# A change to a kernel

A Trainium2 kernel in raw Bass. Each change is traced through the code before it is run; then its result is given, and at the end why.

## The inputs

From the reference program:

~~~python
D_MODEL = 2048
BATCH = 1
SEQ = 256
DEPTH = 1
N_META = 16
CONV_W = D_MODEL // 2
N_CONV_GROUPS = 16
CONV_K = 3
RWKV_W = D_MODEL // 2
HEAD_N = 64
N_RWKV_HEADS = RWKV_W // HEAD_N
DECAY_LORA = 96
AAA_LORA = 96
GATE_LORA = 256
D_FF = 5632
FFN_K = 3
RMS_EPS = 1e-6
GN_EPS = 64e-5
DECAY_SCALE = math.exp(-0.5)
CONV_COLS = 3 * CONV_W
RWKV_COLS = 3 * RWKV_W + DECAY_LORA + AAA_LORA + GATE_LORA
IN_COLS = CONV_COLS + RWKV_COLS
N_MIXERS = 4
HEAD_DIM = 64
N_HEADS = D_MODEL // HEAD_DIM
N_KV_HEADS = N_HEADS // 4
GQA_GROUP = N_HEADS // N_KV_HEADS
WINDOW = 128
Q_BLOCK = 128
DIFF_HEADS = D_MODEL // (2 * HEAD_DIM)
DIFF_V_DIM = 2 * HEAD_DIM
HGRN_HEAD_DIM = 128
HGRN_HEADS = D_MODEL // HGRN_HEAD_DIM
HGRN_CHUNK = 64
IDX_HEADS = 16
IDX_DIM = 64
TOPK_MAX = 256
CONV_WIDTH = 3
NUM_BUCKETS = 32
MAX_DISTANCE = 128
N_SWA = len(range(0, DEPTH, N_MIXERS))
N_DIFF = len(range(1, DEPTH, N_MIXERS))
N_HGRN = len(range(2, DEPTH, N_MIXERS))
SWA_IN = sum(SWA_SPLITS)
def setup_inputs(seed=0):
    out = dict(first_inputs(seed))
    for name, value in second_inputs(seed + 1).items():
        if name != "x":
            out[name + "_2"] = value
    return out
def setup_inputs(seed=0):
    import zlib
    import numpy as np
    out = dict(_drawn_inputs(seed))
    spreads = {}
    factors = {'w_decay_up': 8.0, 'k_k': 7.489, 'ln_x_b': 3.223, 'swa_sinks_2': 5.346}
    for name, (base, spread) in spreads.items():
        noise = np.random.default_rng([zlib.crc32(name.encode()), seed]).standard_normal(out[name].shape)
        drawn = base * np.exp(spread * noise) if base else spread * noise
        out[name] = __import__('jax').numpy.asarray(drawn.astype(out[name].dtype))
    for name, factor in factors.items():
        out[name] = (out[name] * factor).astype(out[name].dtype)
    return out
~~~

## The kernel

This version passes the check below. Parts that the changes do not touch are left out, as marked.

~~~python
import math
from contextlib import ExitStack
import numpy as np
import concourse.bass as bass
from concourse import mybir
F32 = mybir.dt.float32
F32R = mybir.dt.float32r
ALU = mybir.AluOpType
ACT = mybir.ActivationFunctionType
P = 128
D = 2048
KT = D // P
SEQ = 256
N_META = 16
L = SEQ + N_META
D_FF = 5632
FT = D_FF // P
RW = D // 2
RT = RW // P
# ... lines 20 to 30 left out
TR = 12
PROJECTIONS = [("w_in", 13, 8), ("w_out", 4, 8), ("gate_up", 22, 8), ("down", 4, 22),
               ("in2", 6, 8), ("out2", 4, 8), ("up2", 22, 8), ("down2", 4, 22)]
FIRST, GROUPS, CHUNKS = {}, {}, {}
_n = 0
for _name, _g, _c in PROJECTIONS:
    FIRST[_name], GROUPS[_name], CHUNKS[_name] = _n, _g, _c
    _n += _g * _c
N_CHUNKS = _n
RING = 4
# ... lines 41 to 47 stand in the diff
    VEC[_name] = _n
    _n += _w
N_VEC = _n
C = 64
CHUNK_LENGTHS = [64, 64, 64, 64, 16]
LEVELS = [6, 6, 6, 6, 4]
SLOTS_OF = [["gram", "turn"] + [part + str(l) for l in range(1, LEVELS[c]) for part in "PJ"] + ["update", "output"]
            for c in range(len(CHUNK_LENGTHS))]
SLOTS_OF[-1] += ["var"]
SLOT = {}
for _c, _names in enumerate(SLOTS_OF):
    for _name in _names:
        SLOT[_c, _name] = len(SLOT)
# ... lines 61 to 66 left out
FIRST_FILL = 7 * 8
FILL, USED, ENDED = {}, {}, {}
_n = 0
for (_c, _name), _s in SLOT.items():
    _k = HALVES_OF[_c].get(_name, 0)
# ... lines 72 to 81 left out
WEAVE_FIRST = FIRST["in2"] + 24
# ... lines 83 to 91 left out
WOVEN_OUT = (_n - 48) // 2
# ... lines 93 to 103 left out
def program(nc, d):
    with ExitStack() as ctx:
        def sem(name):
            return ctx.enter_context(nc.semaphore(name))
        base = [0]
# ... lines 109 to 112 left out
                return s.enter_context(nc.sbuf_tensor(name, shape, dt))
        def persistent(name, shape, dt=F32):
            t = at(name, shape, dt, base[0])
            size = 4 * int(np.prod(shape[1:]))
            base[0] += -(-size // 32) * 32
            return t
        raw = persistent("raw", [P, RING, 2, 512])
        wh = persistent("wh", [P, RING, 2, 512], F32R)
        wl = persistent("wl", [P, RING, 2, 512], F32R)
        vec = persistent("vec", [P, N_VEC])
        ident = persistent("ident", [P, P])
        ones = persistent("ones", [P, P])
        bones = persistent("bones", [P, P])
        rstd = persistent("rstd", [P, L])
        rstd_post = persistent("rstd_post", [P, L])
        LENT = base[0] - 4 * L
        sq = persistent("sq", [P, 2, L])
        sq_sum = persistent("sq_sum", [P, L])
        sq_last = persistent("sq_last", [P, 4, L])
        root = at("root", [P, L], F32, base[0] - 4 * L)
        eps = persistent("eps", [P, 1])
        gn_eps = persistent("gn_eps", [P, 8])
        squares = persistent("squares", [P, 2, 4])
# ... lines 136 to 145 stand in the diff
        second = region("second", [P, 4, SEQ], 34816)
        z = region("z", [P, 28, L + 1], 52224)
        ych = region("ych", [P, RT, LG], 82816, F32R)
        ycl = region("ycl", [P, RT, LG], 91072, F32R)
        cum = region("cum", [P, RT, L], 99328)
        pe1 = region("pe1", [P, RT, C + 1], 108032)
# ... lines 152 to 196 left out
        mix = region("mix", [P, KT, LG], 116000)
# ... lines 198 to 202 left out
        act2 = region("act2", [P, FT, 2, SEQ], 73248, F32R)
        acth, actl = act2[:, :, 0], act2[:, :, 1]
        mixf = region("mixf", [P, KT, SEQ], 52224)
        ht = region("ht", [P, 2, D], 17408)
# ... lines 207 to 209 left out
        qf = region("qf", [P, KT, SEQ], 52224)
# ... lines 211 to 214 left out
        yy = region("yy", [P, KT, 2, SEQ], 113664, F32R)
# ... lines 216 to 222 left out
        for name, shape in (("sinks", [P, N_HEADS]), ("nsinks", [P, N_HEADS]), ("negmax", [P, 2, 2, 2]),
                            ("rowsum", [P, 2, 2, 2]), ("rdenom", [P, 2, 2, 2])):
            small.append(at(name, shape, F32, _o[0]))
            _o[0] += 4 * int(np.prod(shape[1:]))
        sinks, nsinks, negmax, rowsum, rdenom = small
        mix2 = region("mix2", [P, KT, SEQ], 52224)
# ... lines 229 to 235 stand in the diff
        bias_stored, bias_landed, erow_ready, sinks_landed = (sem("bias_stored"), sem("bias_landed"),
                                                              sem("erow_ready"), sem("sinks_landed"))
        bias_mm = sem("bias_mm")
        x_high, x_low, h_ready = sem("x_high"), sem("x_low"), sem("h_ready")
        sq_ready, sq_added = sem("sq_ready"), sem("sq_added")
        last_sq, gained, eps_ready = sem("last_sq"), sem("gained"), sem("eps_ready")
# ... lines 242 to 277 left out
            sem("nsinks_ready"), sem("sink_ready"), sem("s_ready"), sem("sc_ready"), sem("p_ready"), sem("sum_ready"),
            sem("pn_ready"))
        p_turned, pt_ready, o_done, o_high, o_low = (sem("p_turned"), sem("pt_ready"), sem("o_done"),
                                                     sem("o_high"), sem("o_low"))
        G0, n = {}, 0
        for name, groups, _ in PROJECTIONS:
            G0[name] = n
# ... lines 285 to 290 stand in the diff
        SUMS = [("w_in", L), ("w_out", LG), ("gate_up", LG), ("down", SEQ),
                ("in2", SEQ), ("out2", SEQ), ("up2", SEQ)]
        SUM = {name: s for s, (name, _) in enumerate(SUMS)}
        TOKENS = dict(SUMS)
        OUTPUTS = ("w_out", "down", "out2")
        POST_GAIN = {"w_out": "g_post_mix", "down": "g_post_ffn", "out2": "norm1"}
        WIDE = ("down", "out2")
        SQUARES = {name: KT - 2 if name in OUTPUTS else KT for name in SUM}
# ... lines 299 to 305 left out
        def x_halves(name):
            if name == "up2":
                return x2[:, :, 0], x2[:, :, 1]
            if name == "gate_up":
                return xh[:, :, TG:L], xl[:, :, TG:L]
            return xh, xl
# ... lines 312 to 316 left out
        XSPLIT = {"w_in": 0, "gate_up": 1, "in2": 2, "up2": 3}
# ... lines 318 to 342 left out
        HEAD_ROWS = [slice(0, HEAD), slice(HEAD, P)]
        block = ctx.enter_context(nc.Block())
        @block.sync
        def _(sp):
            def tiles_in(j):
                sp.dma_start(h[:, 2 * j:2 * j + 2, :], d["ht"][:, 2 * j:2 * j + 2, :]).then_inc(h_landed[j], 16)
            constants = [(ones, "ones", consts), (table, "table", consts), (onehot, "onehot", consts),
                         (maskrow, "maskrow", consts), (ident, "ident", consts), (bones, "bones", consts),
                         (aup, "aup", lora_landed), (wdu, "wdu", lora_landed), (reset, "reset", lora_landed),
                         (lmask, "lmask", lora_landed), (gmask, "gmask", lora_landed), (identc, "identc", lora_landed),
                         (center, "center", lora_landed)]
            for name, groups, chunks in PROJECTIONS:
                weights = d[name]
# ... lines 356 to 365 stand in the diff
                            continue
                        sp.dma_start(raw[:, j], weights[j]).then_inc(landed[j], 16)
                        tiles_in(j)
                    later = constants
                    for n in range(RING, 4 * RING):
                        sp.wait_ge(low_ready, n - RING + 1)
                        sp.dma_start(raw[:, n % RING], weights[n]).then_inc(landed[n % RING], 16)
                        if n < 2 * RING:
                            tiles_in(n)
                            continue
                        for dst, src, sem_of in later[0:2]:
# ... lines 377 to 383 stand in the diff
                        sp.wait_ge(low_ready, i * RING + (first + j - RING + 1))
                        sp.dma_start(raw[:, j], weights[i * RING + j]).then_inc(landed[j], 16)
            for x, (t, f0, f1) in enumerate(OUT_PARTS):
                sp.wait_ge(out_ready, x + 1)
                sp.dma_start(d["out"][:, t, f0:f1], ft[:, t, f0:f1]).then_inc(stored, 16)
            sp.wait_ge(stored, 16 * len(OUT_PARTS))
        @block.gpsimd
        def _(pool):
# ... lines 392 to 397 left out
            pool.memset(z[:, 2:4, 1:TR + 1], 0.0).then_inc(z_edge_zero, 1)
            pool.memset(z[:, 12:20, 1:TR + 1], 0.0).then_inc(z_edge_zero, 1)
            pool.wait_ge(eps_ready, 2)
            for s, (name, n) in enumerate(SUMS):
                q0 = SQ0[name]
                def add(k, slot):
                    pool.wait_ge(sq_ready, q0 + k + 1)
                    pool.wait_ge(sq_added, q0 + k)
                    pool.tensor_tensor(sq_sum[:, 0:n], sq_sum[:, 0:n], sq[:, slot, 0:n], ALU.add).then_inc(sq_added, 1)
# ... lines 407 to 442 left out
        def _(act):
            def high(n, slot):
                if not isinstance(n, int):
                    act.wait_ge(landed[slot], (n - slot) * (16 // RING) + 16)
                    act.wait_ge(chunk_used, n - (RING - 1))
                else:
                    act.wait_ge(landed[slot], 16 * (n // RING + 1))
                    if n >= RING:
                        act.wait_ge(chunk_used, n - RING + 1)
                act.activation(wh[:, slot], raw[:, slot], ACT.Copy).then_inc(high_ready, 1)
            def highs(first, count, slot=0):
                if isinstance(first, int):
                    count = clamp(first, count)
                for c in range(count):
                    high(first + c, (slot + c) % RING)
# ... lines 458 to 477 left out
            def x_tile(name, k, t0, gain):
                n = TOKENS[name]
                act.activation(x_halves(name)[0][:, k, 0:n], h[:, k, t0:t0 + n], ACT.Copy, scale=vcol(gain, k)).then_inc(x_high, 1)
                if FIRST[name]:
                    square(h[:, k, t0:t0 + n], SQ0[name] + k, n)
            def opening(name, tile):
                first = FIRST[name]
                for c in range(8):
# ... lines 486 to 488 left out
                    if c == 0 and first == 0:
                        act.wait_ge(half_landed, 16)
                        act.activation(wh[:, 0, 0], raw[:, 0, 0], ACT.Copy).then_inc(half_high, 1)
                    if c == 1 and first == 0:
                        act.activation(wh[:, 1, 1], raw[:, 1, 1], ACT.Copy).then_inc(high_ready, 1)
                    tile(2 * c + 1)
                    if first:
                        if c == 2:
                            highs(first + 5, 1, 1)
                        elif c > 2:
                            highs(first + 2 * c, 2, 2 * c % RING)
                        continue
                    if c == 0:
                        act.wait_ge(landed[0], 16)
                        act.activation(wh[:, 0, 1], raw[:, 0, 1], ACT.Copy).then_inc(high_ready, 1)
                        act.wait_ge(landed[1], 16)
                        act.activation(wh[:, 1, 0], raw[:, 1, 0], ACT.Copy).then_inc(half_high, 1)
                    elif c < 3:
# ... lines 507 to 513 left out
                else:
                    for k in range(KT):
# ... lines 516 to 520 left out
            def mix_group(name, g, src, n):
                if g == 3:
                    x = OUTPUTS.index(name)
                    for k in range(4):
                        if k < 3:
                            act.wait_ge(tile_done, 3 * x + k + 1)
                        else:
                            act.wait_ge(chunk_used, FIRST[name] + 4 * CHUNKS[name])
                        if k < 2:
                            square(ps[:, 4 + k, 0:n], SQ0[name] + KT - 4 + k, n)
# ... lines 531 to 533 left out
                if name in WIDE:
                    b = 4 * (g % 2)
                    act.wait_ge(chunk_used, FIRST[name] + (g + 1) * CHUNKS[name])
# ... lines 537 to 564 left out
                        highs(start + head, count - head, (start + head) % RING)
                    if g in stops:
                        evacuate(g)
                        stops[g]()
                evacuate(GROUPS[name] - 1)
            def more(first, count):
                slot = first % RING
# ... lines 572 to 582 stand in the diff
            opening("w_in", first_tile)
            highs(16, 4)
            act.wait_ge(erow_ready, 1)
            act.dma_start(scratch, erow[:]).then_inc(bias_stored, 16)
            act.wait_ge(vec_rest, 16)
            act.wait_ge(z_ready, 1)
            act.activation(z[:, 0, 1:L + 1], z[:, 0, 1:L + 1], ACT.Tanh).then_inc(pre_act, 1)
            act.activation(z[:, 2:4, 1:L + 1], z[:, 2:4, 1:L + 1], ACT.Sigmoid).then_inc(pre_act, 1)
            def rates(half):
                act.wait_ge(pre_pe, 1 + half)
                for f in range(4 * half, 4 * half + 4):
                    last = act.activation(b_[:, f], ps[:, 4 + f % 4, 0:L], ACT.Sigmoid, bias=vcol("a0", f))
                last.then_inc(pre_act, 1)
            def decay_rates(half):
                act.wait_ge(pre_pe, 3 + half)
                for f in range(4 * half, 4 * half + 4):
                    last = act.activation(sw[:, f], ps[:, f % 4, 0:L], ACT.Sigmoid, bias=vcol("w0", f))
# ... lines 600 to 702 left out
            act.dma_start(h[:], d["ht"]).then_inc(h_again, 16)
            plain("w_out", lambda g: mix_group("w_out", g, mix, LG), ahead=4, late=4)
            take_root("w_out")
            def residual_tile(name, k, t0, gain, base):
                act.wait_ge(h_ready, base + k + 1)
                x_tile(name, k, t0, gain)
            def feed_forward(name, block2):
# ... lines 710 to 719 left out
                def low_halves(p, half):
                    act.wait_ge(chunk_used, p * 16 + (first + 8 + 8 * half))
# ... lines 722 to 748 left out
            opening("gate_up", lambda k: residual_tile("gate_up", k, TG, "g_pre_ffn", 0))
# ... lines 750 to 755 left out
            act.wait_ge(x_high, 48)
# ... lines 757 to 759 left out
            act.wait_ge(chunk_used, FIRST["in2"] + 16)
# ... lines 761 to 807 left out
            act.wait_ge(chunk_used, FIRST["down2"])
            act.dma_start(gain[:], bass.AP(d["gain"].tensor, 0, [[0, P], [1, D]])).then_inc(gain_landed, 16)
            def rows_of_h(t):
                act.wait_ge(h_turned, t + 1)
                act.activation(ht[:, t], ps[:, 4:8, :].rearrange("p b n -> p (b n)"), ACT.Copy).then_inc(ht_ready, 1)
# ... lines 813 to 816 left out
            def squares_of_rows(g):
                if g < 3:
                    act.wait_ge(chunk_used, FIRST["down2"] + (g + 1) * CHUNKS["down2"])
# ... lines 820 to 825 left out
                for t in range(2):
                    if t == 0:
                        act.wait_ge(half_done, 1)
                    else:
                        act.wait_ge(chunk_used, N_CHUNKS)
# ... lines 831 to 839 left out
        def _(dve):
            steps = Count()
            def half_split(n, kk):
                dve.wait_ge((half_high, high_ready)[kk], n + 1)
                dve.tensor_tensor(wl[:, n, kk], raw[:, n, kk], wh[:, n, kk].bitcast(F32), ALU.subtract).then_inc((half_low, low_ready)[kk], 1)
            def low(n, slot):
                dve.wait_ge(high_ready, n + 1)
                dve.tensor_tensor(wl[:, slot], raw[:, slot], wh[:, slot].bitcast(F32), ALU.subtract).then_inc(low_ready, 1)
            def lows(first, count, slot=0):
                for c in range(count):
                    low(first + c, (slot + c) % RING)
            def clamp(first, count):
                return max(0, min(count, N_CHUNKS - first))
            def more(first, count):
                slot = first % RING
                with dve.Fori(0, count // RING) as i:
                    lows(i * RING + first, RING, slot)
                lows(first + count // RING * RING, count % RING, slot)
# ... lines 858 to 867 left out
            def x_low_tile(name, k, t0, gain):
                n = TOKENS[name]
                dve.wait_ge(x_high, 16 * XSPLIT[name] + k + 1)
# ... lines 871 to 873 left out
            def opening(name, pair):
                first = FIRST[name]
                for c in range(8):
                    pair(c)
                    if first:
                        if c == 2:
                            lows(first + 5, 1, 1)
                        elif c > 2:
# ... lines 882 to 886 left out
                    elif c < 3:
# ... lines 888 to 895 left out
            def plain(name, evacuate, skipped=0, stops={}, middles={}, ahead=0, late=0):
                first, per = FIRST[name], CHUNKS[name]
                for g in range(skipped, GROUPS[name]):
# ... lines 899 to 912 left out
                    elif g in middles:
# ... lines 914 to 919 left out
                        evacuate(g)
                        stops[g]()
                evacuate(GROUPS[name] - 1)
            def group_full(name, g):
                ahead = {("w_out", 0): 4, ("in2", 0): 6}.get((name, g), 0)
                dve.wait_ge(chunk_used, FIRST[name] + (g + 1) * CHUNKS[name] + ahead)
# ... lines 926 to 932 stand in the diff
                    x_low_tile("w_in", k, 0, "g_pre_mix")
                    if k == 0:
                        half_split(0, 0)
                    if k == 2:
                        half_split(1, 1)
            opening("w_in", first_pair)
            def z_read(g):
                group_full("w_in", g)
                b = 4 * (g % 2)
                if g == 0:
                    dve.wait_ge(z_edge_zero, 3)
                    dve.tensor_tensor(z[:, 0:2, 1:L + 1], ps[:, 0:2, 0:L], over(rstd[:, 0:L], 2), ALU.mult)
                    dve.tensor_tensor(z[:, 2:4, TR + 1:L + 1], ps[:, 2:4, TR:L], over(rstd[:, TR:L], 2),
                                      ALU.mult).then_inc(group_read, 1)
                    return
                if g in (3, 4):
                    dve.tensor_tensor(z[:, 4 * g:4 * g + 4, TR + 1:L + 1], ps[:, b:b + 4, 0:L - TR], over(rstd[:, TR:L], 4),
# ... lines 950 to 957 left out
            def z_shift(g):
# ... lines 959 to 964 left out
                for k in range(4 * g, 4 * g + 4):
                    last = dve.scalar_tensor_tensor(z[:, k, 1:L + 1], zd[:, k % 4], vcol("mu", k), z[:, k, 1:L + 1],
# ... lines 967 to 983 left out
            def decay_sums():
                dve.wait_ge(lora_landed, 16 * 7)
# ... lines 986 to 1017 left out
            dve.wait_ge(consts, 16 * 6)
# ... lines 1019 to 1027 left out
            dve.wait_ge(vec_rest, 16)
# ... lines 1029 to 1064 left out
            def conv_read(s):
# ... lines 1066 to 1069 left out
                dve.wait_ge(chunk_used, 8 * (g + 1))
# ... lines 1071 to 1087 left out
            def conv_rest(s):
                for age in range(4):
# ... lines 1090 to 1097 left out
                    elif part == 1 and age == 1:
                        dve.wait_ge(dve_step, conv_step[0])
                        for j in range(4):
                            last = dve.tensor_scalar(cc[:, j], cg[:, j, 0:LG], vcol("conv_w", 4 * half + j), None, ALU.mult)
                        last.then_inc(dve_step, 1)
                        conv_step[0] = steps.add()
                    elif part == 1:
                        tap = age - 1
                        dve.wait_ge(dve_step, conv_step[0])
                        for j in range(4):
                            last = dve.scalar_tensor_tensor(
                                cc[:, j], cg[:, j, tap:tap + LG], vcol("conv_w", RT * tap + 4 * half + j), cc[:, j],
# ... lines 1110 to 1115 left out
                    elif part == 2 and age == 0:
# ... lines 1117 to 1119 left out
                    elif part == 2 and age == 2 and half == 0:
# ... lines 1121 to 1133 left out
            def bonus_keys(c):
                now = slice(1 + T0[c], 1 + T0[c] + CHUNK_LENGTHS[c])
                zr = z[:, 12:20, now]
                r_k = vec[:, VEC["r_k"]:VEC["r_k"] + RT].unsqueeze(2).broadcast_to([P, RT, CHUNK_LENGTHS[c]])
# ... lines 1138 to 1280 left out
            def mix_out(name, dst, n):
                def evacuate(g):
                    if g == 3:
                        for k in range(4):
                            if k < 2:
                                dve.wait_ge(sq_ready, SQ0[name] + KT - 4 + k + 1)
# ... lines 1287 to 1302 left out
            dve.wait_ge(h_again, 16)
# ... lines 1304 to 1309 left out
            def residual_pairs(name, src, n, t0, gain):
                base = 16 * (XSPLIT[name] - 1)
                def pair(c):
                    if c == 0:
                        dve.wait_ge(gained, 3 * base // 4 + 12)
# ... lines 1315 to 1317 left out
                    for k in (2 * c, 2 * c + 1):
                        dve.wait_ge(h_ready, base + k + 1)
# ... lines 1320 to 1346 left out
            def feed_forward(name, block2):
# ... lines 1348 to 1356 left out
                def gated(p):
# ... lines 1358 to 1363 left out
                    dve.wait_ge(chunk_used, p * 16 + (first + (14 if opened else 8)))
# ... lines 1365 to 1372 left out
                    convolve(cv, p * 4, "conv_ffn2" if block2 else "conv_ffn", 2 * FT if block2 else FT, between,
                             cv_ready)
                def upped(p):
                    def between(x):
                        lows(p * 16 + (first + 21 + x), 1, 1 + x)
                    dve.wait_ge(chunk_used, p * 16 + (first + 16))
                    if block2:
# ... lines 1380 to 1385 left out
                        convolve(ut, p * 4 + FT, "conv_ffn2", 2 * FT, between)
# ... lines 1387 to 1421 left out
            opening("gate_up", residual_pairs("gate_up", mix, LG, TG, "g_pre_ffn"))
# ... lines 1423 to 1506 left out
            def gained_rows(g):
# ... lines 1508 to 1520 left out
                for t in range(2):
# ... lines 1522 to 1526 left out
                    for row, f0, f1 in OUT_PARTS:
                        if row == t:
                            dve.scalar_tensor_tensor(ft[:, t, f0:f1], ft[:, t, f0:f1], spread[:, t:t + 1], ht[:, t, f0:f1],
# ... lines 1530 to 1532 left out
        def _(pe):
            def group(name, g, parity, moving, n, before=None):
                per = CHUNKS[name]
                chunks_of(name, g * per + FIRST[name], (FIRST[name] + parity * per) % RING, parity, moving, n,
                          range(per), before)
            def last_group(name, moving, n):
                per = CHUNKS[name]
                n0 = FIRST[name] + 3 * per
                pe.wait_ge(group_read, G0[name] + 2)
                for c in range(per):
                    pe.wait_ge(low_ready, n0 + c + 1)
                    slot = (n0 + c) % RING
                    order = [(kk, m) for kk in range(2) for m in range(4)]
                    if c == per - 1:
                        order = [(kk, m) for m in range(4) for kk in range(2)]
                    for kk, m in order:
                        k = 2 * c + kk
                        hi, lo = moving(k)
                        out = ps[:, 4 + m, 0:n]
                        w_high, w_low = wh[:, slot, kk, m * P:(m + 1) * P], wl[:, slot, kk, m * P:(m + 1) * P]
                        pe.matmul(out, w_high, hi, start=(k == 0), stop=False)
                        pe.matmul(out, w_high, lo, start=False, stop=False)
                        last = pe.matmul(out, w_low, hi, start=False, stop=(k == 2 * per - 1))
# ... lines 1556 to 1566 stand in the diff
                        hi, lo = moving(k)
                        if before and lo is not None and FIRST[name] and k == 0:
                            pe.wait_ge(x_high, 16 * XSPLIT[name] + 1)
                            for w in (wh, wl):
                                for m in range(4):
                                    if m == 3:
                                        pe.wait_ge(h_ready, 16 * (XSPLIT[name] - 1) + 2)
                                    pe.matmul(ps[:, 4 * parity + m, 0:n], w[:, slot, 0, m * P:(m + 1) * P], hi, start=(w is wh),
                                              stop=False)
                            before(0)
                            for m in range(4):
                                last = pe.matmul(ps[:, 4 * parity + m, 0:n], wh[:, slot, 0, m * P:(m + 1) * P], lo, start=False,
                                                 stop=False)
                            continue
                        if before:
                            before(k)
                        for m in range(4):
                            out = ps[:, 4 * parity + m, skip[m]:n]
                            w_high, w_low = wh[:, slot, kk, m * P:(m + 1) * P], wl[:, slot, kk, m * P:(m + 1) * P]
                            if lo is None:
                                pe.matmul(ps[:, 4 * parity + m, :].rearrange("p (s n) -> p s n", s=2), w_high, hi,
                                          start=(k == 0), stop=False)
                                last = pe.matmul(out, w_low, hi[:, 0], start=False, stop=(k == 2 * per - 1))
                                continue
                            high, low = hi[:, skip[m]:n], lo[:, skip[m]:n]
                            pe.matmul(out, w_high, high, start=(k == 0), stop=False)
                            pe.matmul(out, w_high, low, start=False, stop=False)
                            last = pe.matmul(out, w_low, high, start=False, stop=(k == 2 * per - 1))
                    last.then_inc(chunk_used, 1)
# ... lines 1596 to 1625 left out
            def whole(name, moving, halves, n, before):
                for parity in range(2):
                    pe.wait_ge(group_read, G0[name] + parity - 1)
                    group(name, parity, parity, moving, n, None if parity else before)
                pe.wait_ge(group_read, G0[name] + 1)
                group(name, 2, 0, moving, n)
                last_group(name, halves, n)
                square_sum(name)
            def open_two(name, moving, n, second=None):
                for x, (g, c) in enumerate(TWO):
# ... lines 1636 to 1639 left out
                    chunks_of(name, at_chunk, at_chunk % RING, g, moving[g], n[g], range(c, c + 1),
                              None if g else tile_ready(name))
                    if (g, c) == (0, 7):
                        square_sum(name)
            def x_of(n):
                return lambda k: (xh[:, k, 0:n], xl[:, k, 0:n])
            def tile_ready(name):
                return lambda k: pe.wait_ge(x_low, 16 * XSPLIT[name] + k + 1)
# ... lines 1648 to 1663 stand in the diff
                for i in range(4):
                    f = 4 * half + i
                    for k in range(parts):
                        last = pe.matmul(ps[:, b + i, 0:n], lhs(f, k), rhs(f, k), start=(k == 0), stop=(k == parts - 1))
                last.then_inc(pre_pe, 1)
            def head_lengths(half):
                for i in range(4):
                    for rows in HEAD_ROWS:
                        last = pe.matmul(ps[rows, 4 + i, 0:L], bones[rows, rows], rkr[rows, 4 * half + i, :], start=True, stop=True)
# ... lines 1673 to 1677 left out
            def piece(g, c0, c1):
                n0 = 8 * g + c0
                moving, n = (x_receptance, L - TR) if g in (3, 4) else (x_of(L), L)
                chunks_of("w_in", n0, n0 % RING, g % 2, moving, n, range(c0, c1))
            piece(1, 0, 6)
            pe.wait_ge(consts, 16 * 6)
# ... lines 1684 to 1686 left out
            square_sum("w_in")
# ... lines 1688 to 1690 left out
            pe.wait_ge(lora_landed, 16 * 7)
# ... lines 1692 to 1716 left out
            group("w_in", 5, 1, x_of(L), L)
            pe.wait_ge(group_read, 5)
            group("w_in", 6, 0, x_of(L), L)
            def x_conv(k):
                return xh[:, k, TG - 2:L], xl[:, k, TG - 2:L]
# ... lines 1722 to 1725 left out
            def fill(s):
                for x in FILL[s]:
                    n, kk = FIRST_FILL + x // 2, x % 2
# ... lines 1729 to 1739 left out
                    if kk == 0:
                        pe.wait_ge(low_ready, n + 1)
                    for m in range(4):
# ... lines 1743 to 1745 left out
                        w_high, w_low = wh[:, n % RING, kk, m * P:(m + 1) * P], wl[:, n % RING, kk, m * P:(m + 1) * P]
                        pe.matmul(out, w_high, hi, start=(k == 0), stop=False)
                        pe.matmul(out, w_high, lo, start=False, stop=False)
                        last = pe.matmul(out, w_low, hi, start=False, stop=(x < 96 and k == KT - 1))
                    if kk:
                        last.then_inc(chunk_used, 1)
            def head(b, f, lhs, rhs, crossed=False, start=True, stop=True, n=C, rows=C):
                for e in range(2):
                    o = 64 * (1 - e if crossed else e)
                    last = pe.matmul(ps[o:o + rows, b, C * f:C * f + n], lhs[HEAD_ROWS[e]], rhs[HEAD_ROWS[e]], start=start,
                                     stop=stop)
                return last
            def head_sum(b, f, c, lhs, rhs):
                for rows in HEAD_ROWS:
                    last = pe.matmul(ps[rows, b, C * f:C * f + CHUNK_LENGTHS[c]], lhs[rows, rows], rhs[rows], start=True, stop=True)
# ... lines 1761 to 1780 left out
            for c in range(N_RC):
# ... lines 1782 to 1789 left out
                for part in (1, 0):
                    if c and part == 0:
                        pe.wait_ge(st_ready, c)
                    for f in (0, 4, 1, 5, 2, 6, 3, 7):
                        for e in range(2):
                            rows = HEAD_ROWS[1 - e if (f < 4) == (part == 1) else e]
                            last = pe.matmul(ps[rows, 4 + 2 * part + f // 4, P * (f % 4):P * (f % 4 + 1)],
# ... lines 1797 to 1804 left out
                def turn_v(f):
                    return head(4, f, z[:, 20 + f, 1 + t0:1 + t0 + n], center, f < 4, rows=n)
# ... lines 1807 to 1833 left out
                for l in range(1, LEVELS[c]):
# ... lines 1835 to 1854 left out
                    elif l == 2:
# ... lines 1856 to 1871 left out
                    elif l == 3:
# ... lines 1873 to 1887 left out
                    elif l == 4:
# ... lines 1889 to 1913 left out
                    for f in range(RT):
# ... lines 1915 to 1917 left out
                        elif c and f < 4:
# ... lines 1919 to 1922 left out
                    elif c:
# ... lines 1924 to 1930 left out
                def half_head(b, f, lhs, rhs, crossed, start, stop, n):
                    for e in range(2):
                        rows = HEAD_ROWS[1 - e if crossed else e]
                        last = pe.matmul(ps[rows, b + f // 4, C * (f % 4):C * (f % 4) + n], lhs[HEAD_ROWS[e]], rhs[HEAD_ROWS[e]],
# ... lines 1935 to 1989 left out
            chunks_of("w_out", FIRST["w_out"] + 4, 0, 1, y_of, LG, range(0, 4))
            pe.wait_ge(y_low, 4)
            chunks_of("w_out", FIRST["w_out"] + 8, 0, 0, y_of, LG, range(4, 8))
            chunks_of("w_out", FIRST["w_out"] + 12, 0, 1, y_of, LG, range(4, 8))
# ... lines 1994 to 2016 left out
            def down(name, p0):
                whole(name, lambda k: (act2[:, k], None), lambda k: (act2[:, k, 0], act2[:, k, 1]), SEQ,
# ... lines 2019 to 2021 left out
            def values_by_rows(n, c):
                pe.wait_ge(low_ready, n + 1)
                for kk in range(2):
                    k = 2 * c + kk
                    for t in range(2):
                        tokens, out = slice(QB * t, QB * (t + 1)), ps[:, 4 + t, :]
                        pe.matmul(out, xh[:, k, tokens], wh[:, n % RING, kk, :], start=(k == 0), stop=False)
                        pe.matmul(out, xh[:, k, tokens], wl[:, n % RING, kk, :], start=False, stop=False)
                        last = pe.matmul(out, xl[:, k, tokens], wh[:, n % RING, kk, :], start=False, stop=(k == KT - 1))
                last.then_inc(chunk_used, 1)
# ... lines 2032 to 2036 left out
            open_two("in2", (x_of(SEQ), x_of(SEQ)), (SEQ, SEQ), values_by_rows)
            def in2_piece(g, c0, c1):
                n0 = FIRST["in2"] + 8 * g + c0
                chunks_of("in2", n0, n0 % RING, 0, x_of(SEQ), SEQ, range(c0, c1))
# ... lines 2041 to 2043 left out
            def fill_attention(part):
                for x in part:
                    n, kk = WEAVE_FIRST + x // 2, x % 2
                    if kk == 0:
                        pe.wait_ge(low_ready, n + 1)
                    if x < 48:
# ... lines 2050 to 2052 left out
                        hi, lo = xh[:, k, 0:SEQ], xl[:, k, 0:SEQ]
# ... lines 2054 to 2058 left out
                    for m in range(4):
                        w_high, w_low = wh[:, n % RING, kk, m * P:(m + 1) * P], wl[:, n % RING, kk, m * P:(m + 1) * P]
                        if x >= 48:
                            pe.matmul(ps[:, m, :], w_high, yy[:, k].rearrange("p s n -> p (s n)"), start=(k == 0), stop=False)
                            last = pe.matmul(ps[:, m, 0:SEQ], w_low, yy[:, k, 0], start=False, stop=(k == KT - 1))
# ... lines 2064 to 2066 left out
                        last = pe.matmul(ps[:, m, 0:SEQ], w_low, hi, start=False, stop=(k == KT - 1))
                    if kk:
                        last.then_inc(chunk_used, 1)
            def scores(i):
# ... lines 2071 to 2077 left out
                for b, (q0, cols) in enumerate(((0, slice(0, QB)), (QB, slice(QB, 384)))):
                    for e in range(2):
                        rows = HEAD_ROWS[e]
                        last = pe.matmul(ps[:, 4 + e, cols], qf[rows, i, q0:q0 + QB], kf[rows, g2, 0:QB + q0], start=True, stop=True)
# ... lines 2082 to 2114 left out
            n0 = FIRST["out2"] + WOVEN_OUT
            chunks_of("out2", n0, n0 % RING, 0, lambda k: (yy[:, k], None), SEQ, range(WOVEN_OUT, 8),
# ... lines 2117 to 2124 left out
            def turn_h(t):
# ... lines 2126 to 2129 left out
                for k in range(KT):
# ... lines 2131 to 2134 left out
            for g in range(4):
# ... lines 2136 to 2139 left out
                order = [(c, kk, t) for c in range(per) for kk in range(2) for t in range(2)]
                if g == 3:
                    tail = [(c, kk, t) for t in range(2) for c in range(per - 4, per) for kk in range(2)]
                    order = order[:-16] + tail
                for c, kk, t in order:
                    n = FIRST["down2"] + g * per + c
                    slot = n % RING
                    k = 2 * c + kk
                    if g == 0 and c in (9, 11) and kk == t == 0:
                        turn_h((c - 9) // 2)
                    if t == 0:
                        pe.wait_ge(low_ready, n + 1)
# ... lines 2152 to 2155 left out
                    pe.matmul(out, acth[:, k, tokens], wh[:, slot, kk, :], start=(k == 0), stop=False)
                    pe.matmul(out, acth[:, k, tokens], wl[:, slot, kk, :], start=False, stop=False)
                    last = pe.matmul(out, actl[:, k, tokens], wh[:, slot, kk, :], start=False, stop=(k == 2 * per - 1))
                    if kk and t:
                        last.then_inc(chunk_used, 1)
                    elif (g, c, kk) == (3, per - 1, 1):
                        last.then_inc(half_done, 1)
def _features(v):
    return np.asarray(v).reshape(-1, P).T
def _chunks(w):
    rows, cols = w.shape
    w = w.reshape(rows // 256, 2, P, cols // 512, 512)
    return np.ascontiguousarray(w.transpose(3, 0, 2, 1, 4)).reshape(-1, P, 2, 512)
def _pad(w, axis, n):
    widths = [(0, 0)] * w.ndim
    widths[axis] = (0, n)
    return np.pad(w, widths)
def _lora_parts(v, axis):
    a, b, c = np.split(v, [LORA, 2 * LORA], axis=axis)
    return [_pad(a, axis, P - LORA), _pad(b, axis, P - LORA), c]
def _constants():
    i = np.arange(P)
    same_head = (i[:, None] // C == i[None, :] // C).astype(np.float32)
    src, dst = i[:, None] % C, i[None, :] % C
    lsrc, ldst = i[:, None] % C, np.arange(C)[None, :]
    lmask = np.stack([(lsrc // (2 * m) == ldst // (2 * m)) * (lsrc % (2 * m) < m) * (ldst % (2 * m) >= m)
                      for m in (1, 2, 4, 8, 16, 32)], axis=1)
    t = np.arange(C)[None, :]
    gmask = np.stack([(i[:, None] % C) < t, (i[:, None] % C) <= t], axis=1)
    identc = lsrc == ldst
    center = identc - 1.0 / HEAD
    reset = np.ones((P, L))
    reset[:, 0:L:C] = 0.0
    dist = np.arange(384) - (QB - 1)
    ok = (dist >= 0) & (dist < QB)
    near = np.maximum(dist, 0)
    far = np.log(np.maximum(near, 1).astype(np.float32) / np.float32(16)) / np.float32(math.log(8.0))
    bucket = np.where(near < 16, near, np.minimum(16 + (far * 16).astype(np.int32), 31))
    onehot = (np.arange(32)[:, None] == bucket[None, :]) & ok[None, :]
    maskrow = np.broadcast_to(np.where(ok, 0.0, MASKED), (32, 384))
    return {"ident": np.eye(P), "ones": np.ones((P, P)), "bones": same_head, "lmask": lmask, "gmask": gmask,
            "identc": identc, "center": center, "reset": reset, "onehot": onehot, "maskrow": maskrow}
_OUT = (P, 2, D)
def kernel(**inputs):
    import concourse.bacc as bacc
    from concourse.bass_utils import run_bass_kernel_spmd
    a = {k: np.asarray(v) for k, v in inputs.items()}
    hidden = np.concatenate([a["meta_tokens"], a["x"][0]], axis=0)
    conv, rwkv = a["w_in"][:, :3 * RW], a["w_in"][:, 3 * RW:]
    gate_b, gate_c, hx = np.split(conv, 3, axis=1)
    order = np.r_[RW:2 * RW, 0:RW, 2 * RW:3 * RW]
    columns = _lora_parts(rwkv[:, 3 * RW:], 1) + [rwkv[:, order]]
    for half in range(2):
        cut = slice(512 * half, 512 * half + 512)
        columns += [gate_c[:, cut], hx[:, cut], gate_b[:, cut]]
    gate, up = np.split(a["w_gate_up"], 2, axis=1)
    gate_up = np.stack([gate.reshape(D, -1, 512), up.reshape(D, -1, 512)], axis=2).reshape(D, -1)
    up2 = a["ffn_w_up_2"][0].reshape(D, 2, -1, 512).transpose(0, 2, 1, 3).reshape(D, -1)
    heads = a["swa_w_in_2"][0][:, :D].reshape(D, 4, 2, 4, HEAD).transpose(0, 1, 3, 2, 4).reshape(D, D)
# ... lines 2215 to 2221 stand in the diff
        return np.concatenate([w[[8 * g + c for g, c in TWO]], w[16:]])
    w_out = _chunks(a["w_out"])
    w_out = w_out[np.r_[0:4, 8:12, 4:8, 12:32]]
    arrays = {
        "ht": hidden.T.reshape(KT, P, L).transpose(1, 0, 2),
        "w_in": _chunks(np.concatenate(columns, axis=1)), "w_out": w_out, "gate_up": opened(_chunks(gate_up)),
# ... lines 2228 to 2233 stand in the diff
    }
    nc = bacc.Bacc("TRN2", target_bir_lowering=False, num_devices=1, dynamic_dma_scratch_size=1024)
    named, d = {}, {}
    for name, v in arrays.items():
        v = np.ascontiguousarray(v)
        named[f"in_{name}"] = v
# ... lines 2240 to 2243 left out
    return np.ascontiguousarray(out.transpose(1, 0, 2).reshape(SEQ, D))[None]
~~~

## The check

Each version is built for the chip and then run in the instruction-level simulator with its race detector on. The run must end, and the outputs must be finite and agree with the reference within bounds. A version can fail by a data race, a semaphore race, a deadlock, NaN or inf, wrong values, a read of memory that it has not written, or a refusal by the build. The simulator fills memory that was never written with NaN and refuses most reads of bytes that still belong to an earlier tile. The race detector takes semaphore waits and drains, with what follows from them, as order. Queue order serves between TensorE's matmuls and transposes, except in the row-tile case below; on another engine it does not order a compute instruction's write after an earlier compute instruction's read, whatever the distance. It also counts as data races, when nothing orders them, two engines on one PSUM bank and 32-partition quadrant, reads included; two matmuls from different row tiles of one tiling mode into one bank and quadrant; and two Pool instructions in which different Q7 cores both read or both write the same 16 partitions, the cores being counted from each operand's start partition. A wait on an engine's compute instruction covers its earlier compute instructions. Most reads of SBUF or PSUM bytes last written under another tensor's name are refused, padding included.

## Change 1, to the kernel above

~~~diff
--- before.py
+++ after.py
@@ -41,7 +41,7 @@
 TWO = [(g, c) for c in range(6) for g in range(2)] + [(0, 6), (0, 7), (1, 6), (1, 7)]
 VEC = {}
 _n = 0
-for _name, _w in [("g_pre_mix", KT), ("g_post_mix", KT), ("g_pre_ffn", KT), ("g_post_ffn", KT),
+for _name, _w in [("g_post_mix", KT), ("g_pre_ffn", KT), ("g_post_ffn", KT),
                   ("norm0", KT), ("norm1", KT), ("norm2", KT), ("mu", 28), ("w0", RT),
                   ("a0", RT), ("k_k", RT), ("k_a", RT), ("r_k", RT), ("ln_w", RT), ("ln_b", RT),
                   ("conv_w", 3 * RT), ("conv_ffn", 3 * FT), ("conv_ffn2", 6 * FT)]:
@@ -136,10 +136,11 @@
         sums = persistent("sums", [P, 2, 2])
         partial, spread = sums[:, 0], sums[:, 1]
         warmed = gn_eps
-        R = base[0]
+        R = base[0] + 4 * KT
         def region(name, shape, offset, dt=F32):
             return at(name, shape, dt, R + offset)
-        h = region("h", [P, KT, L], 0)
+        lead = region("lead", [P, KT + KT * L], -4 * KT)
+        h = lead[:, KT:KT + KT * L].rearrange("p (k n) -> p k n", n=L)
         xx = region("xx", [P, 2, KT, L], 17408, F32R)
         xh, xl = xx[:, 0], xx[:, 1]
         x2 = region("x2", [P, KT, 2, SEQ], 17408, F32R)
@@ -229,7 +230,7 @@
         ps = ctx.enter_context(nc.psum_tensor("ps", [P, 8, 512], F32))
         landed = [sem(f"landed{i}") for i in range(RING)]
         high_ready, low_ready, chunk_used = sem("high_ready"), sem("low_ready"), sem("chunk_used")
-        vec_landed, consts, h_again, lora_landed = sem("vec_landed"), sem("consts"), sem("h_again"), sem("lora_landed")
+        consts, h_again, lora_landed = sem("consts"), sem("h_again"), sem("lora_landed")
         h_landed = [sem(f"h_landed{i}") for i in range(8)]
         vec_rest, spare_ready = sem("vec_rest"), sem("spare_ready")
         half_landed, half_high, half_low = sem("half_landed"), sem("half_high"), sem("half_low")
@@ -285,6 +286,8 @@
             n += groups
         scratch = nc.dram_tensor("bias_rows", [N_HEADS, 384], F32, kind="Internal").ap()
         def vcol(name, i):
+            if name == "g_pre_mix":
+                return lead[:, i:i + 1]
             return vec[:, bass.ds(VEC[name] + i, 1)]
         def over(ap, tiles):
             return ap.unsqueeze(1).broadcast_to([ap.shape[0], tiles, ap.shape[1]])
@@ -356,10 +359,10 @@
                 first = FIRST[name]
                 if first == 0:
                     for j in range(RING):
-                        if j == 1:
+                        if j == 2:
                             sp.wait_ge(h_landed[0], 16)
-                        if j >= 2:
-                            sp.wait_ge(landed[j - 2], 16)
+                        if j == 3:
+                            sp.wait_ge(landed[0], 16)
                         if j == 0:
                             sp.dma_start(raw[:, 0, 0], weights[0, :, 0]).then_inc(half_landed, 16)
                             sp.dma_start(raw[:, 0, 1], weights[0, :, 1]).then_inc(landed[0], 16)
@@ -377,7 +380,7 @@
                             sp.dma_start(dst[:], d[src]).then_inc(sem_of, 16)
                         later = later[2:]
                         if n == 3 * RING - 1:
-                            sp.dma_start(vec[:, KT:N_VEC], d["vec"][:, KT:N_VEC]).then_inc(vec_rest, 16)
+                            sp.dma_start(vec[:], d["vec"]).then_inc(vec_rest, 16)
                 start = 4 if first == 0 else 0
                 with sp.Fori(start, groups * chunks // RING) as i:
                     for j in range(RING):
@@ -572,11 +575,9 @@
                 with act.Fori(0, count // RING) as i:
                     highs(i * RING + first, RING, slot)
                 highs(first + count // RING * RING, count % RING, slot)
-            act.dma_start(h[:, 0:2, :], d["ht"][:, 0:2, :]).then_inc(h_landed[0], 16)
-            act.dma_start(vec[:, 0:KT], d["vec"][:, 0:KT]).then_inc(vec_landed, 16)
+            act.dma_start(lead[:, 0:KT + 2 * L], d["lead"]).then_inc(h_landed[0], 16)
             act.wait_ge(eps_ready, 2)
             act.activation(warmed[:, 1:2], eps[:], ACT.Sqrt)
-            act.wait_ge(vec_landed, 16)
             def first_tile(k):
                 act.wait_ge(h_landed[k // 2], 16)
                 x_tile("w_in", k, 0, "g_pre_mix")
@@ -926,7 +927,6 @@
             def banks(g, t, n):
                 b = 4 * (g % 2)
                 return ps[:, b:b + 4, t:t + n]
-            dve.wait_ge(vec_landed, 16)
             def first_pair(c):
                 for k in (2 * c, 2 * c + 1):
                     dve.wait_ge(h_landed[k // 2], 16)
@@ -1556,11 +1556,10 @@
                         if c == per - 1 and kk and m < 3:
                             last.then_inc(tile_done, 1)
                     last.then_inc(chunk_used, 1)
-            def chunks_of(name, n0, slot0, parity, moving, n, rows, before=None, whole=True, skip=(0, 0, 0, 0)):
+            def chunks_of(name, n0, slot0, parity, moving, n, rows, before=None, skip=(0, 0, 0, 0)):
                 per = CHUNKS[name]
                 for c in rows:
-                    if whole:
-                        pe.wait_ge(low_ready, n0 + (c - rows[0] + 1))
+                    pe.wait_ge(low_ready, n0 + (c - rows[0] + 1))
                     slot = (slot0 + c - rows[0]) % RING
                     for kk in range(2):
                         k = 2 * c + kk
@@ -1648,16 +1647,27 @@
             pe.wait_ge(spare_ready, 1)
             for _ in range(14):
                 pe.matmul(ps[:, 7, 0:P], sq_last[:, 0, 0:P], sq_last[:, 0, 0:P], start=True, stop=True)
-            pe.wait_ge(half_low, 1)
-            def tile_and_half(k):
+            GATE_INPUTS = (0, 0, TR, TR)
+            def first_half(k):
+                slot, kk = k // 2, k % 2
+                pe.wait_ge((half_high, high_ready)[kk], slot + 1)
+                pe.wait_ge(x_high, k + 1)
+                for m in range(4):
+                    t0 = GATE_INPUTS[m]
+                    pe.matmul(ps[:, m, t0:L], wh[:, slot, kk, m * P:(m + 1) * P], xh[:, k, t0:L], start=(k == 0), stop=False)
                 pe.wait_ge(x_low, k + 1)
-                if k % 2:
-                    pe.wait_ge(low_ready, k // 2 + 1)
-                elif k:
-                    pe.wait_ge(half_low, k // 2 + 1)
-            GATE_INPUTS = (0, 0, TR, TR)
-            chunks_of("w_in", 0, 0, 0, x_of(L), L, range(0, 2), tile_and_half, False, GATE_INPUTS)
-            chunks_of("w_in", 2, 2, 0, x_of(L), L, range(2, 8), tile_ready("w_in"), True, GATE_INPUTS)
+                for m in range(4):
+                    t0 = GATE_INPUTS[m]
+                    pe.matmul(ps[:, m, t0:L], wh[:, slot, kk, m * P:(m + 1) * P], xl[:, k, t0:L], start=False, stop=False)
+                pe.wait_ge((half_low, low_ready)[kk], slot + 1)
+                for m in range(4):
+                    t0 = GATE_INPUTS[m]
+                    last = pe.matmul(ps[:, m, t0:L], wl[:, slot, kk, m * P:(m + 1) * P], xh[:, k, t0:L], start=False, stop=False)
+                if kk:
+                    last.then_inc(chunk_used, 1)
+            for k in range(4):
+                first_half(k)
+            chunks_of("w_in", 2, 2, 0, x_of(L), L, range(2, 8), tile_ready("w_in"), GATE_INPUTS)
             def x_receptance(k):
                 return xh[:, k, TR:L], xl[:, k, TR:L]
             def per_tile(b, half, lhs, rhs, n, parts=1):
@@ -2215,7 +2225,7 @@
     in2 = np.concatenate([a["swa_w_in_2"][0][:, D:], heads], axis=1)
     out2 = a["swa_w_out_2"][0].reshape(4, 2, 4, HEAD, D).transpose(0, 2, 1, 3, 4).reshape(D, D)
     mu = np.concatenate(_lora_parts(a["mu_rwkv"][3 * RW:], 0) + [a["mu_rwkv"][order]])
-    vectors = [a["g_pre_mix"], a["g_post_mix"], a["g_pre_ffn"], a["g_post_ffn"], *a["norm_g_2"][0][0:3], mu, a["w0"], a["a0"],
+    vectors = [a["g_post_mix"], a["g_pre_ffn"], a["g_post_ffn"], *a["norm_g_2"][0][0:3], mu, a["w0"], a["a0"],
                a["k_k"], a["k_a"], a["r_k"].reshape(-1), a["ln_x_w"], a["ln_x_b"], a["conv_w"].reshape(-1),
                a["conv_ffn"].reshape(-1), a["ffn_conv_2"][0].reshape(-1)]
     def opened(w):
@@ -2228,6 +2238,7 @@
         "down": _chunks(a["w_down"]), "in2": opened(_chunks(in2)), "out2": _chunks(out2), "up2": opened(_chunks(up2)),
         "down2": _chunks(a["ffn_w_down_2"][0]),
         "vec": np.concatenate([_features(v) for v in vectors], axis=1),
+        "lead": np.concatenate([_features(a["g_pre_mix"]), hidden.T[0:P], hidden.T[P:2 * P]], axis=1),
         "wdu": a["w_decay_up"], "aup": a["a_up"], "gup": a["g_up"].reshape(2, P, RW).transpose(1, 0, 2),
         "gain": a["norm_g_2"][0][3:4], "table": a["rel_bias_table_2"], "sinks": np.broadcast_to(a["swa_sinks_2"][0], (P, N_HEADS)),
         **{k: np.asarray(v, np.float32) for k, v in _constants().items()},
~~~

### Trace

1. Hunks in order.
 - VEC drops g_pre_mix, so N_VEC falls by KT = 16.
 - R gains 4*KT; new region `lead` [P, 16 + 16*272] starts at R - 64, and h becomes a view of it.
 - vec_landed goes; vcol("g_pre_mix", i) reads lead.
 - SP start-up waits move: j == 2 waits h_landed[0], j == 3 waits landed[0].
 - The vec DMA now loads all columns under vec_rest.
 - ACT issues one DMA for lead columns 0:560, replacing two, and loses a wait.
 - DVE loses its vec_landed wait.
 - chunks_of loses `whole`.
 - PE opens chunks 0 and 1 by first_half (banks 0 to 3), then chunks 2 to 7.
 - The host drops a vector and adds "lead".

2. Addresses. Does h move, or does lead overlap a persistent tensor? vec shrinks by 16 * 4 = 64 bytes. `persistent` rounds to 32, and 64 is a multiple of 32, so base[0] falls by exactly 64. R = base[0] + 64 is therefore the old R, and every region keeps its address. lead begins at R - 64 = base[0], the first byte after the last persistent tensor. Its columns 16 onward begin at R, where h was, with 16*272 elements. The total space does not grow.

3. View. `lead[:, KT:KT + KT * L].rearrange("p (k n) -> p k n", n=L)` gives [P, 16, 272] with row step 272, the former layout. The printed uses, such as `h[:, k, t0:t0 + n]`, `h[:, 2 * j:2 * j + 2, :]` and `h[:]`, slice an access pattern legally. All writes and reads of h now carry the name lead, on both sides. The reload `act.dma_start(h[:], d["ht"])` rewrites all of h under that name after other regions have used the bytes.

4. Data of lead. d["lead"] has 16 + 272 + 272 = 560 columns, and the destination `lead[:, 0:KT + 2 * L]` has 560. The old tile k of ht is hidden.T rows 128k to 128k+127; `hidden.T[0:P]` and `hidden.T[P:2 * P]` are tiles 0 and 1. `_features(a["g_pre_mix"])` puts feature 128k+p at [p, k], and `lead[:, i:i + 1]` reads column k as the [P, 1] scale. The values agree.

5. Who orders the gain reads? ACT: first_tile(0) runs `act.wait_ge(h_landed[0], 16)` before x_tile, and the lead DMA is that semaphore's only writer. In SP the j == 0 branch ends in `continue`, so tiles_in(0) is never issued; j = 1 to 7 fill h_landed[1..7]. For k = 15 ACT waits h_landed[7], but it passed h_landed[0] earlier. DVE does likewise: `dve.wait_ge(h_landed[k // 2], 16)` at k = 0 precedes every x_low_tile. Those waits replace vec_landed fully, since the full 16 means all the data landed.

6. Remaining vectors. VEC's list and `vectors` both drop the first entry, so both begin with g_post_mix and keep the same order. The old rest DMA covered columns KT onward; the new one covers all columns, with the same semaphore and amount. g_post_mix and later gains were already behind vec_rest. No printed reader takes VEC["g_pre_mix"].

7. SP waits. Can dropping landed[1] before j = 3, or loosening j = 1, hurt? The first four writes go to distinct raw slots that nothing has used. For n = 4, slot 0 is rewritten after low_ready >= 1, and n = 5 waits low_ready >= 2, after chunk 1's landing and split. landed[1] therefore never has two DMAs in flight. The j == 2 and j == 3 waits need only the lead DMA and chunk 0's second half, both already issued or issued by ACT with no earlier wait. No cycle arises.

8. ACT increments against first_half. In c = 0 the sequence is tile 0; wh[0,0] with half_high 1; tile 1; wh[0,1] with high_ready 1; wh[1,0] with half_high 2. In c = 1, wh[1,1] with high_ready 2 precedes tile(3). PE waits: k = 0 half_high >= 1, x_high >= 1; k = 1 high_ready >= 1, x_high >= 2; k = 2 half_high >= 2, x_high >= 3; k = 3 high_ready >= 2, x_high >= 4. Each threshold names exactly the write it needs, and each semaphore has ACT alone as visible incrementer.

9. Low parts. x_low >= k+1 guards xl[:, k]. wl needs half_low >= 1, low_ready >= 1, half_low >= 2, low_ready >= 2 for k = 0..3. half_split(n, kk) increments `(half_low, low_ready)[kk]`. (0,0) comes at k == 0 and (1,1) at k == 2 in first_pair; the calls for (0,1) and (1,0) lie in left-out, unchanged lines. The old PE waits used the same thresholds: half_low >= 1 and 2, low_ready >= 1 and 2. Not weaker, then.

10. Deadlock. ACT's first wait on PE is for chunk 4, chunk_used >= 1. PE gives that after k = 1, which needs x_low 2 and low_ready 1, available from ACT's c = 0 work and DVE. The printed DVE splits wait only on ACT here, so every wait has a producer that is ahead of it.

11. PSUM flags. For k = 0 the first pass issues `start=(k == 0)` once in each of banks 0, 1, 2, 3, one group per bank. The Trainium skill's PSUM page says first_mm clears bits over the whole bank in the written quadrants; here one matmul per bank has it, before anything else accumulates there. For m = 2, 3 the columns are 12:272 in all three passes, the same as in chunks_of with skip. The next two passes and k = 1..3 use start False and add. k = 15 in chunks_of has stop. The products are hi*hi, wh*xl, wl*xh, the former three, with only the order changed. Same-bank matmuls are full row tiles in queue order, and the warm-up matmuls use bank 7.

12. chunk_used. `if kk: last.then_inc(chunk_used, 1)` fires at k = 1 and k = 3, giving 2. chunks_of then begins with n0 = 2, waits low_ready >= 3 at c = 2, slot 2, and ends at chunk_used 8. ACT's rewrite of wh slot 0 waits chunk_used >= 1, which covers all reads of chunk 0, earlier instructions on PE included.

13. Signature. The new call's ninth positional argument is GATE_INPUTS, now `skip`. The visible other calls pass at most `before`. The tail of the "out2" call is left out and cannot be checked. The branch with FIRST[name] is not taken, as FIRST["w_in"] is 0.

14. Weighing. No fault is found. The riskiest new access is PE's read of xh and wh before the low halves exist; `pe.wait_ge(x_high, k + 1)` and `pe.wait_ge((half_high, high_ready)[kk], slot + 1)` close it. The gain column read is closed by h_landed[0]. The forecast is a pass, with small residue in unseen uses of h, vec_landed or `whole`.

Verdict before the run: it passes the check (chance of passing: 91 in 100).

### Result

The version passed the check. It also gave the right result on a Trainium2 chip.

## Why change 1 passed

A near version read memory that it had not written, or went out of bounds:

~~~text
RuntimeError: Attempt to read data for sbuf tensor h (id: 40) accessed memory that's potentially conflicting with
  - lead (line 115, 
~~~

From that version to this one:

~~~diff
--- before.py
+++ after.py
@@ -45,10 +45,8 @@
                   ("norm0", KT), ("norm1", KT), ("norm2", KT), ("mu", 28), ("w0", RT),
                   ("a0", RT), ("k_k", RT), ("k_a", RT), ("r_k", RT), ("ln_w", RT), ("ln_b", RT),
-                  ("conv_w", 3 * RT), ("conv_ffn", 3 * FT), ("conv_ffn2", 6 * FT),
-                  ("g_pre_mix", KT)]:
+                  ("conv_w", 3 * RT), ("conv_ffn", 3 * FT), ("conv_ffn2", 6 * FT)]:
     VEC[_name] = _n
     _n += _w
 N_VEC = _n
-N_REST = N_VEC - KT
 C = 64
 CHUNK_LENGTHS = [64, 64, 64, 64, 16]
@@ -122,4 +120,5 @@
         wh = persistent("wh", [P, RING, 2, 512], F32R)
         wl = persistent("wl", [P, RING, 2, 512], F32R)
+        vec = persistent("vec", [P, N_VEC])
         ident = persistent("ident", [P, P])
         ones = persistent("ones", [P, P])
@@ -138,10 +137,9 @@
         partial, spread = sums[:, 0], sums[:, 1]
         warmed = gn_eps
-        vec = persistent("vec", [P, N_VEC])
-        R = base[0]
+        R = base[0] + 4 * KT
         def region(name, shape, offset, dt=F32):
             return at(name, shape, dt, R + offset)
-        h = region("h", [P, KT, L], 0)
-        lead = region("lead", [P, KT + 2 * L], -4 * KT)
+        lead = region("lead", [P, KT + KT * L], -4 * KT)
+        h = lead[:, KT:KT + KT * L].rearrange("p (k n) -> p k n", n=L)
         xx = region("xx", [P, 2, KT, L], 17408, F32R)
         xh, xl = xx[:, 0], xx[:, 1]
@@ -289,4 +287,6 @@
         scratch = nc.dram_tensor("bias_rows", [N_HEADS, 384], F32, kind="Internal").ap()
         def vcol(name, i):
+            if name == "g_pre_mix":
+                return lead[:, i:i + 1]
             return vec[:, bass.ds(VEC[name] + i, 1)]
         def over(ap, tiles):
@@ -381,5 +381,5 @@
                         later = later[2:]
                         if n == 3 * RING - 1:
-                            sp.dma_start(vec[:, 0:N_REST], d["vec"]).then_inc(vec_rest, 16)
+                            sp.dma_start(vec[:], d["vec"]).then_inc(vec_rest, 16)
                 start = 4 if first == 0 else 0
                 with sp.Fori(start, groups * chunks // RING) as i:
@@ -576,5 +576,5 @@
                     highs(i * RING + first, RING, slot)
                 highs(first + count // RING * RING, count % RING, slot)
-            act.dma_start(lead[:], d["lead"]).then_inc(h_landed[0], 16)
+            act.dma_start(lead[:, 0:KT + 2 * L], d["lead"]).then_inc(h_landed[0], 16)
             act.wait_ge(eps_ready, 2)
             act.activation(warmed[:, 1:2], eps[:], ACT.Sqrt)
~~~

The likeliest break is the single start-up DMA that carries the gain and tiles 0 and 1 of h together. In the near version `lead` was a region of its own, [P, KT + 2 * L] at -4 * KT, laid over the end of `vec` and over the first two tiles of `h`, which was another region. The DMA wrote under the name lead and x_tile read `h[:, k, t0:t0 + n]`. The addresses were right, but the message refuses the read of h as conflicting with lead. The rule is the check's: most reads of bytes last written under another tensor's name are refused.

Here `h = lead[:, KT:KT + KT * L].rearrange("p (k n) -> p k n", n=L)` makes h a view, so the write and the reads bear one name. The gain had the same exposure: g_pre_mix stood last in VEC, and vec, the last persistent tensor, ended at R, so `lead` covered its 16 columns. `return lead[:, i:i + 1]` ends that; the message names only h, so a refusal of the vec read is not run. Order comes from `act.wait_ge(h_landed[0], 16)` and DVE's like wait, which cover both gain and tiles.

The trace in hindsight. The forecast was right. Step 3 decided it: h is a view of lead, "on both sides" one name; step 5 closed the gain read, and step 2 the address (16 * 4 = 64 bytes, so R is unchanged). Step 14 ranked PE's early read as riskiest, while the near run failed on the name. Step 8's opening tile 0, step 9's splits (0,1) and (1,0), and step 3's remark that other regions used h's bytes rest on left-out lines. The pass settles, for the simulator, the doubts about the "out2" call's tail and unseen uses of h, vec_landed and `whole`; the chip run is reported right as well.

To carry over. When one DMA is made to fill what were two tensors, check that every later read goes through the name that the DMA wrote, by a view of that tensor, since under this check matching addresses are not enough.
